# A change to a kernel

A Trainium2 kernel in Tile. Each change is traced through the code before it is run; then its result is given, and at the end why.

## The inputs

From the reference program:

~~~python
D_MODEL = 1024
BATCH = 1
SEQ = 1024
DEPTH = 1
D_MIX = D_MODEL
D_SSM = D_MIX // 2
SSM_GROUP = 16
N_SSM_GROUPS = D_SSM // SSM_GROUP
SSM_STATE = 64
N_DIR = 2
D_FOURIER = D_MIX - D_SSM
N_FOURIER_HEADS = 4
FOURIER_HEAD_DIM = D_FOURIER // N_FOURIER_HEADS
D_FF = 2816
CONV_WIDTH = 3
RMS_EPS = 1e-6
DT_MIN = 1e-3
DT_MAX = 1e-1
kernel_name = "hymba_style_s5_fnet_convffn_encoder"
_drawn_inputs = setup_inputs
def setup_inputs(seed: int = 0) -> dict:
    key = jax.random.key(seed)
    ks = jax.random.split(key, 24)
    f32 = jnp.float32
    G, P, H = N_SSM_GROUPS, SSM_STATE, SSM_GROUP
    def nrm(k, shape, scale):
        return jax.random.normal(k, shape, f32) * scale
    x = jax.random.normal(ks[0], (BATCH, SEQ, D_MODEL), f32)
    g_mix = 1.0 + nrm(ks[1], (DEPTH, D_MODEL), 0.02)
    w_in = nrm(ks[2], (DEPTH, D_MODEL, D_MIX), D_MODEL ** -0.5)
    ssm_lam_re = -0.5 * jnp.exp(nrm(ks[3], (DEPTH, N_DIR, G, P), 0.05))
    n_idx = jnp.arange(P, dtype=f32)
    ssm_lam_im = math.pi * n_idx + nrm(ks[4], (DEPTH, N_DIR, G, P), 0.01)
    ssm_log_dt = jax.random.uniform(ks[5], (DEPTH, N_DIR, G), f32,
                                    math.log(DT_MIN), math.log(DT_MAX))
    b_scale = (2.0 * H) ** -0.5
    ssm_b_re = nrm(ks[6], (DEPTH, N_DIR, G, P, H), b_scale)
    ssm_b_im = nrm(ks[7], (DEPTH, N_DIR, G, P, H), b_scale)
    c_scale = P ** -0.5
    ssm_c_re = nrm(ks[8], (DEPTH, N_DIR, G, H, P), c_scale)
    ssm_c_im = nrm(ks[9], (DEPTH, N_DIR, G, H, P), c_scale)
    ssm_d = nrm(ks[10], (DEPTH, D_SSM), 1.0)
    w_glu = nrm(ks[11], (DEPTH, D_SSM, D_SSM), D_SSM ** -0.5)
    b_glu = nrm(ks[12], (DEPTH, D_SSM), 0.02)
    w_fourier = nrm(ks[13], (DEPTH, N_FOURIER_HEADS, FOURIER_HEAD_DIM, FOURIER_HEAD_DIM),
                    FOURIER_HEAD_DIM ** -0.5)
    w_out = nrm(ks[14], (DEPTH, D_MIX, D_MODEL), D_MIX ** -0.5)
    g_ffn = 1.0 + nrm(ks[15], (DEPTH, D_MODEL), 0.02)
    w_up = nrm(ks[16], (DEPTH, D_MODEL, 2 * D_FF), D_MODEL ** -0.5)
    conv_w = nrm(ks[17], (DEPTH, CONV_WIDTH, 2 * D_FF), CONV_WIDTH ** -0.5)
    conv_b = nrm(ks[18], (DEPTH, 2 * D_FF), 0.02)
    w_down = nrm(ks[19], (DEPTH, D_FF, D_MODEL), D_FF ** -0.5)
    g_final = 1.0 + nrm(ks[20], (D_MODEL,), 0.02)
    return {
        "x": x, "g_mix": g_mix, "w_in": w_in,
        "ssm_lam_re": ssm_lam_re, "ssm_lam_im": ssm_lam_im, "ssm_log_dt": ssm_log_dt,
        "ssm_b_re": ssm_b_re, "ssm_b_im": ssm_b_im, "ssm_c_re": ssm_c_re, "ssm_c_im": ssm_c_im,
        "ssm_d": ssm_d, "w_glu": w_glu, "b_glu": b_glu, "w_fourier": w_fourier,
        "w_out": w_out, "g_ffn": g_ffn, "w_up": w_up, "conv_w": conv_w, "conv_b": conv_b,
        "w_down": w_down, "g_final": g_final,
    }
def setup_inputs(seed=0):
    import zlib
    import numpy as np
    out = dict(_drawn_inputs(seed))
    spreads = {}
    factors = {'g_mix': 4.707,
     'ssm_lam_re': 8.0,
     'b_glu': 8.0,
     'g_ffn': 4.033,
     'conv_b': 4.046,
     'g_final': 2.95}
    for name, (base, spread) in spreads.items():
        noise = np.random.default_rng([zlib.crc32(name.encode()), seed]).standard_normal(out[name].shape)
        drawn = base * np.exp(spread * noise) if base else spread * noise
        out[name] = __import__('jax').numpy.asarray(drawn.astype(out[name].dtype))
    for name, factor in factors.items():
        out[name] = (out[name] * factor).astype(out[name].dtype)
    return out
~~~

## The kernel

This version passes the check below.

~~~python
import math
from contextlib import ExitStack
import numpy as np
import concourse.bass as bass
import concourse.tile as tile
from concourse import mybir
from concourse.masks import make_identity
from concourse._compat import with_exitstack
F32 = mybir.dt.float32
F32R = mybir.dt.float32r
I32 = mybir.dt.int32
BF16 = mybir.dt.bfloat16
AF = mybir.ActivationFunctionType
ALU = mybir.AluOpType
PSUM = bass.MemoryType.PSUM
DRAM = bass.MemoryType.DRAM
P = 128
L = 1024
D = 1024
NS = 8
NCH = 128
D_FF = 2816
NFF = D_FF // P
G = 32
EPS = 1e-6
MAGIC = 12582912.0
LA = 3
NBM = 4
NTM = 2
NWP = 5
NSPLIT = 9
NTAB = 1026
NT4 = 9
def bc(ap, axis, n):
    ap = ap.unsqueeze(axis)
    shape = list(ap.shape)
    shape[axis] = n
    return ap.broadcast_to(shape)
@with_exitstack
def encoder_block(
    ctx: ExitStack,
    tc: tile.TileContext,
    x, g_mix, w_in, lam_re, lam_im, log_dt, b_re, b_im, c_re, c_im,
    d_skip, w_glu, b_glu, w_four, w_out, g_ffn, w_up, conv_w, conv_b,
    w_down, g_final, hdft, dtab, alt, dmask, out,
    dbg=None,
):
    nc = tc.nc
    V, A, PE, GP = nc.vector, nc.scalar, nc.tensor, nc.gpsimd
    ps = ctx.enter_context(tc.tile_pool(name="ps", bufs=4, space=PSUM))
    dram = ctx.enter_context(tc.tile_pool(name="dram", bufs=1, space=DRAM))
    const = ctx.enter_context(tc.tile_pool(name="const", bufs=1))
    outer = ctx.enter_context(tc.tile_pool(name="outer", bufs=1))
    chain = {}
    last_mm = [None]
    def bank(name):
        return ps.tile([P, 512], F32, name=name, tag="bank_a")
    def bank2(name):
        return ps.tile([P, 512], F32, name=name, tag="bank_b")
    def after(ins, prev):
        tc.add_manual_dep(
            ins.ins, prev.ins.name,
            mybir.DependencyInfo(mybir.DependencyClass.NoSync, mybir.DependencyReason.DATA),
            reason="issue order",
        )
    def mm(o, lhsT, rhs, start, stop, key=None):
        i = PE.matmul(o, lhsT, rhs, start=start, stop=stop)
        last_mm[0] = i
        if key is not None:
            if key in chain:
                after(i, chain[key])
            chain[key] = i
        return i
    def t4(name, dt=F32, shape=(P, 1024)):
        return outer.tile(list(shape), dt, name=name, tag="t4", bufs=NT4)
    ident = const.tile([P, P], F32, name="ident")
    make_identity(nc, ident)
    def gbc(src, t, prev=None):
        i = nc.sync.dma_start(t, src.partition_broadcast(P))
        if prev is not None:
            after(i, prev)
        A.activation(t, t, AF.Copy, scale=-1.0 / 8192.0)
        return t
    def split(dst_hi, dst_lo, src):
        A.activation(dst_hi, src, AF.Copy)
        return V.tensor_sub(dst_lo, src, dst_hi.bitcast(F32))
    st_chain = []
    def st_load(i):
        if st_chain:
            after(i, st_chain[-1])
        st_chain.append(i)
    def load_split(src, a, name, w=None):
        st = outer.tile([P, 512], F32, name=name + "_st", tag="st", bufs=3)
        sv = st.rearrange("p (a b) -> p a b", a=a) if a > 1 else st
        st_load(nc.sync.dma_start(sv, src))
        if w is None:
            w = outer.tile([P, 2, 512], F32R, name=name, tag="wp", bufs=NWP)
        split(w[:, 0], w[:, 1], st)
        return w.rearrange("p t (a b) -> p t a b", a=a) if a > 1 else w
    def load_cols(src, c0, name):
        v = src[:, c0:c0 + P].rearrange("(k p) c -> p k c", p=P)
        return [load_split(v[:, 4 * i:4 * i + 4], 4, f"{name}_{i}") for i in range(2)]
    def rstd_of(ss, name):
        v = const.tile([P, 1], F32, name=name + "_v", tag="rs_v", bufs=2)
        V.tensor_scalar(v, ss, 1.0 / D, EPS, ALU.mult, ALU.add)
        y = const.tile([P, 1], F32, name=name + "_y", tag="rs_y", bufs=2)
        t = const.tile([P, 1], F32, name=name + "_t", tag="rs_t", bufs=2)
        V.tensor_scalar(y.bitcast(I32), v.bitcast(I32), -0.5, float(0x5F3759DF), ALU.mult, ALU.add)
        for c in (-3.0, -12.0, -768.0):
            V.scalar_tensor_tensor(t, y, v, y, ALU.mult, ALU.mult)
            V.scalar_tensor_tensor(y, t, c, y, ALU.add, ALU.mult)
        return y
    def normed(src, gb, name, alloc):
        ss = const.tile([P, 1], F32, name=name + "_ss", tag="ss", bufs=2)
        hg = alloc(name + "_hg")
        xs = alloc(name + "_xs")
        GP.tensor_mul(hg, src, gb)
        A.activation(xs, src, AF.Square, accum_out=ss)
        r = rstd_of(ss, name)
        return hg, xs, r
    def norm_transpose(src, gb, s, xh, xl, name, alloc):
        hg, xs, r = normed(src, gb, name, alloc)
        V.tensor_scalar(xs, hg, r, None, ALU.mult)
        return transposed(xs, s, xh, xl, name)
    def transposed(xs, s, xh, xl, name):
        for hf in range(2):
            pt = bank2(f"{name}_pt{hf}")
            for k in range(4):
                PE.transpose(pt[:, k * P:(k + 1) * P], xs[:, (4 * hf + k) * P:(4 * hf + k + 1) * P], ident)
            pv = pt.rearrange("p (k t) -> p k t", k=4)
            oh = xh[:, 4 * hf:4 * hf + 4, s * P:(s + 1) * P]
            ol = xl[:, 4 * hf:4 * hf + 4, s * P:(s + 1) * P]
            A.activation(oh, pv, AF.Copy)
            last = V.tensor_sub(ol, pv, oh.bitcast(F32))
        return last
    def proj(w, xh, xl, name, ns=(0, 1)):
        pp = {n: bank(f"{name}_{n}") for n in ns}
        for k in range(8):
            for wi, xx in ((0, xh), (0, xl), (1, xh)):
                for n in ns:
                    mm(pp[n], w[k // 4][:, wi, k % 4], xx[:, k, n * 512:(n + 1) * 512],
                       start=(k == 0 and wi == 0 and xx is xh), stop=(k == 7 and wi == 1))
        return pp
    xv = x[0].rearrange("(c s) d -> s c d", s=NS)
    ov = out.rearrange("o (c s) d -> (o s) c d", s=NS)
    s5 = tc.tile_pool(name="s5", bufs=1)
    sp = s5.__enter__()
    def q(name, shape=(P, G), dt=F32, tag="q", bufs=13):
        return sp.tile(list(shape), dt, name=name, tag=tag, bufs=bufs)
    def keep(name, shape=(P, G), dt=F32):
        return sp.tile(list(shape), dt, name=name)
    NG = 2
    NB = G // NG
    W = 130
    xh = outer.tile([P, 8, L], F32R, name="xh", tag="x32", bufs=2)
    xl = outer.tile([P, 8, L], F32R, name="xl", tag="x32", bufs=2)
    xrs = [t4(f"xr{s}") for s in range(NS)]
    nc.sync.dma_start(xrs[0], xv[0])
    gm = gbc(g_mix[0], t4("gm"))
    def norm1(s):
        xr = xrs[s]
        ss = const.tile([P, 1], F32, name=f"n1_{s}_ss", tag="ss", bufs=2)
        junk = q(f"n1_{s}_sq", (P, D), BF16, tag="t3", bufs=1)
        A.activation(junk, xr, AF.Square, accum_out=ss)
        r = rstd_of(ss, f"n1_{s}")
        if s == 0:
            V.scalar_tensor_tensor(xr, xr, r, gm, ALU.mult, ALU.mult)
        else:
            GP.tensor_mul(xr, xr, gm)
            A.activation(xr[:, 0:512], xr[:, 0:512], AF.Copy, scale=r)
            V.tensor_scalar(xr[:, 512:1024], xr[:, 512:1024], r, None, ALU.mult)
        transposed(xr, s, xh, xl, f"n1_{s}")
    for s in range(1, 4):
        nc.sync.dma_start(xrs[s], xv[s])
    for s in range(4):
        norm1(s)
    win = {}
    def load_win(ct):
        win[ct] = load_cols(w_in[0], ct * P, f"win{ct}")
    load_win(0)
    for s in range(4, NS):
        nc.sync.dma_start(xrs[s], xv[s])
    load_win(1)
    prow = outer.tile([G, 512], F32, name="prow", tag="st", bufs=3)[:, 0:384].rearrange("g (a n) -> g a n", a=3)
    nc.sync.dma_start(prow[:, 0].rearrange("g (d p) -> g d p", d=2), lam_re[0].rearrange("d g p -> g d p"))
    nc.sync.dma_start(prow[:, 1].rearrange("g (d p) -> g d p", d=2), lam_im[0].rearrange("d g p -> g d p"))
    ldt = sp.tile([G, 2], F32, name="ldt")
    nc.sync.dma_start(ldt, log_dt[0].rearrange("d g -> g d"))
    rawb = keep("rawb", (P, NB, 2, NG, 16))
    rawc = keep("rawc", (P, NB, 2, NG, 16))
    for i, src in enumerate((b_re, b_im)):
        rt = outer.tile([P, 512], F32, name=f"rawb{i}_st", tag="st", bufs=3)
        for d in range(2):
            nc.sync.dma_start(rt[d * 64:(d + 1) * 64].rearrange("p (g h) -> p g h", g=G),
                              src[0, d].rearrange("g p h -> p g h"))
        A.activation(rawb[:, :, i].rearrange("p b g h -> p b (g h)"), rt.rearrange("p (b n) -> p b n", b=NB), AF.Copy)
    for s in range(4, NS):
        norm1(s)
    V.tensor_copy(prow[:, 2].rearrange("g (d p) -> g d p", d=2), bc(ldt, 2, 64))
    pp = bank2("pp")
    for i in range(3):
        PE.transpose(pp[:, i * G:(i + 1) * G], prow[:, i], ident[:G, :G])
    prm = keep("prm", (P, 3, G))
    V.tensor_copy(prm.rearrange("p a g -> p (a g)"), pp[:, :3 * G])
    lre, lim = prm[:, 0], prm[:, 1]
    for i, src in enumerate((c_re, c_im)):
        rt = outer.tile([P, 512], F32, name=f"rawc{i}_st", tag="st", bufs=3)
        rv = rt.rearrange("p (c d n) -> p c d n", c=4, d=2)
        for d in range(2):
            nc.sync.dma_start(rv[:, :, d], src[0, d].rearrange("(c g) h n -> (g h) c n", c=4))
        pb = bank2(f"praw{i}")
        for c in range(4):
            PE.transpose(pb[:, c * P:(c + 1) * P], rv[:, c].rearrange("p d n -> p (d n)"), ident)
        A.activation(rawc[:, :, i].rearrange("p b g h -> p b (g h)"), pb.rearrange("p (b n) -> p b n", b=NB),
                     AF.Copy, scale=(-1.0 if i else 1.0))
    def exp_acc(z, name):
        zc = q(name + "_zc")
        V.tensor_scalar(zc, z, -104.0, 100.0, ALU.max, ALU.min)
        n = q(name + "_n")
        V.tensor_scalar(n, zc, 1.4426950408889634, MAGIC, ALU.mult, ALU.add)
        V.tensor_scalar(n, n, MAGIC, None, ALU.subtract)
        r = q(name + "_r")
        V.scalar_tensor_tensor(r, n, -0.693145751953125, zc, ALU.mult, ALU.add)
        V.scalar_tensor_tensor(r, n, -1.42860682030941723212e-6, r, ALU.mult, ALU.add)
        p = q(name + "_p")
        V.tensor_scalar(p, r, 1.0 / 5040.0, None, ALU.mult)
        for k in (6, 5, 4, 3, 2, 1):
            V.scalar_tensor_tensor(p, p, 1.0 / math.factorial(k), r, ALU.add, ALU.mult)
        V.tensor_scalar(n, n, -127.0, 128.0, ALU.max, ALU.min)
        e = q(name + "_e", dt=I32)
        V.tensor_scalar(e, n, 127.0, 8388608.0, ALU.add, ALU.mult)
        V.scalar_tensor_tensor(p, p, 1.0, e.bitcast(F32), ALU.add, ALU.mult)
        return p
    dt = exp_acc(prm[:, 2], "dt")
    av = q("av")
    V.tensor_mul(av, lre, dt)
    th = q("th")
    V.tensor_mul(th, lim, dt)
    er = exp_acc(av, "er")
    kk = q("kk")
    V.tensor_scalar(kk, th, 1.0 / math.pi, MAGIC, ALU.mult, ALU.add)
    V.tensor_scalar(kk, kk, MAGIC, None, ALU.subtract)
    rr = q("rr")
    V.scalar_tensor_tensor(rr, kk, -3.140625, th, ALU.mult, ALU.add)
    V.scalar_tensor_tensor(rr, kk, -9.67502593994140625e-4, rr, ALU.mult, ALU.add)
    V.scalar_tensor_tensor(rr, kk, -1.509957990978376432e-7, rr, ALU.mult, ALU.add)
    hk = q("hk")
    V.tensor_scalar(hk, kk, 0.5, None, ALU.mult)
    hr = q("hr")
    V.tensor_scalar(hr, hk, MAGIC, None, ALU.add)
    V.tensor_scalar(hr, hr, MAGIC, None, ALU.subtract)
    V.tensor_sub(hk, hk, hr)
    V.tensor_mul(hk, hk, hk)
    sg = q("sg")
    V.tensor_scalar(sg, hk, -8.0, 1.0, ALU.mult, ALU.add)
    zz = q("zz")
    V.tensor_mul(zz, rr, rr)
    sn = q("sn")
    V.tensor_scalar(sn, zz, 1.0 / math.factorial(13), None, ALU.mult)
    for k in (11, 9, 7, 5, 3):
        c = (1.0 if k % 4 == 1 else -1.0) / math.factorial(k)
        V.scalar_tensor_tensor(sn, sn, c, zz, ALU.add, ALU.mult)
    V.scalar_tensor_tensor(sn, sn, 1.0, rr, ALU.add, ALU.mult)
    V.tensor_mul(sn, sn, sg)
    cs = q("cs")
    V.tensor_scalar(cs, zz, -1.0 / math.factorial(14), None, ALU.mult)
    for k in (12, 10, 8, 6, 4, 2):
        c = (1.0 if k % 4 == 0 else -1.0) / math.factorial(k)
        V.scalar_tensor_tensor(cs, cs, c, zz, ALU.add, ALU.mult)
    V.scalar_tensor_tensor(cs, cs, 1.0, sg, ALU.add, ALU.mult)
    pw = t4("pw", shape=(P, 4, 8, G))
    pwr, pwi, ta, tb = (pw[:, i] for i in range(4))
    V.tensor_mul(pwr[:, 0], er, cs)
    V.tensor_mul(pwi[:, 0], er, sn)
    def cmul(eng, outr, outi, ar, ai, br_, bi_, ta, tb):
        eng.tensor_mul(ta, ar, br_)
        eng.tensor_mul(tb, ai, bi_)
        eng.tensor_sub(outr, ta, tb)
        eng.tensor_mul(ta, ar, bi_)
        eng.tensor_mul(tb, ai, br_)
        eng.tensor_add(outi, ta, tb)
    for n in (1, 2, 4):
        cmul(V, pwr[:, n:2 * n], pwi[:, n:2 * n], pwr[:, 0:n], pwi[:, 0:n],
             bc(pwr[:, n - 1], 1, n), bc(pwi[:, n - 1], 1, n), ta[:, :n], tb[:, :n])
    den = q("den")
    V.tensor_mul(den, lre, lre)
    d2 = q("d2")
    V.tensor_mul(d2, lim, lim)
    V.tensor_add(den, den, d2)
    rec = q("rec")
    V.reciprocal(rec, den)
    V.tensor_mul(d2, den, rec)
    V.tensor_scalar(d2, d2, -1.0, 2.0, ALU.mult, ALU.add)
    V.tensor_mul(rec, rec, d2)
    qr = q("qr")
    V.tensor_mul(qr, lre, rec)
    qi = q("qi")
    V.scalar_tensor_tensor(qi, lim, -1.0, rec, ALU.mult, ALU.mult)
    lm1 = q("lm1")
    V.tensor_scalar(lm1, pwr[:, 0], -1.0, None, ALU.add)
    fr = q("fr")
    fi = q("fi")
    cmul(V, fr, fi, lm1, pwi[:, 0], qr, qi, ta[:, 0], tb[:, 0])
    r8 = keep("r8")
    V.tensor_mul(r8, er, er)
    V.tensor_mul(r8, r8, r8)
    V.tensor_mul(r8, r8, r8)
    ec, es = cs, sn
    for j in range(3):
        e2, s2 = q(f"e2_{j}"), q(f"s2_{j}")
        cmul(V, e2, s2, ec, es, ec, es, ta[:, 0], tb[:, 0])
        ec, es = e2, s2
    V.tensor_mul(ta[:, 0], ec, ec)
    V.tensor_mul(tb[:, 0], es, es)
    V.tensor_add(ta[:, 0], ta[:, 0], tb[:, 0])
    V.tensor_scalar(ta[:, 0], ta[:, 0], -0.5, 1.5, ALU.mult, ALU.add)
    V.tensor_mul(ec, ec, ta[:, 0])
    V.tensor_mul(es, es, ta[:, 0])
    ecn = q("ecn")
    V.tensor_scalar(ecn, es, -1.0, None, ALU.mult)
    gst = keep("gst", (P, 8, NB, 3, NG))
    pst = keep("pst", (P, 8, NB, 3, NG))
    w1t = keep("w1t", (P, NB, 2, NG, 16))
    w2t = keep("w2t", (P, NB, 3, NG, 8))
    def part(a, i):
        return a[:, :, :, i]
    def grp(a):
        return a.rearrange("p s (b g) -> p s b g", g=NG)
    def place(dst, src, fwd):
        for i in range(2):
            for half, r in ((slice(0, 64), fwd), (slice(64, 128), not fwd)):
                A.activation(part(dst, i)[half], grp(src[i][half, ::-1] if r else src[i][half]), AF.Copy)
    gt = t4("gt", shape=(P, 4, 8, G))
    gr_, gi_ = gt[:, 0], gt[:, 1]
    for o, f in ((gr_, fr), (gi_, fi)):
        V.tensor_copy(o[:, 0], f)
    cmul(V, gr_[:, 1:8], gi_[:, 1:8], pwr[:, 0:7], pwi[:, 0:7], bc(fr, 1, 7), bc(fi, 1, 7), gt[:, 2, 0:7], gt[:, 3, 0:7])
    place(gst, (gr_, gi_), True)
    pt_ = t4("pt", shape=(P, 4, 8, G))
    cmul(V, pt_[:, 0], pt_[:, 1], pwr, pwi, bc(ec, 1, 8), bc(ecn, 1, 8), pt_[:, 2], pt_[:, 3])
    place(pst, (pt_[:, 0], pt_[:, 1]), False)
    A.activation(part(gst, 2), part(gst, 0), AF.Copy)
    A.activation(part(pst, 2), part(pst, 0), AF.Copy)
    V.tensor_scalar(es[64:128], es[64:128], -1.0, None, ALU.mult)
    def pair(a):
        return a.rearrange("p (b g) -> p b g", g=NG)
    cur = (ec, es)
    for wt_, lv in ((w1t, 4), (w2t, 3)):
        wr, wi = wt_[:, :, 0], wt_[:, :, 1]
        GP.memset(wr[:, :, :, 0], 1.0)
        GP.memset(wi[:, :, :, 0], 0.0)
        for j in range(lv):
            n = 1 << j
            tw = q(f"tw{lv}_{j}", (P, 2, NB, NG, 8), tag="t3", bufs=1)
            cmul(GP, wr[:, :, :, n:2 * n], wi[:, :, :, n:2 * n], wr[:, :, :, :n], wi[:, :, :, :n],
                 bc(pair(cur[0]), 3, n), bc(pair(cur[1]), 3, n), tw[:, 0, :, :, :n], tw[:, 1, :, :, :n])
            nx = (q(f"wc_{lv}_{j}"), q(f"ws_{lv}_{j}"))
            cmul(V, nx[0], nx[1], cur[0], cur[1], cur[0], cur[1], ta[:, 1], tb[:, 1])
            cur = nx
    GP.tensor_copy(w2t[:, :, 2], w2t[:, :, 0])
    dmk = keep("dmk", (P, 16))
    nc.sync.dma_start(dmk[96:128], dmask)
    scd = keep("scd", (P, 2, NG, W))
    scr = keep("scr", (P, NG, W))
    cbr = keep("cbr", (P, 8, 2, 16))
    cbi = keep("cbi", (P, 8, 2, 16))
    for t in (scd, scr, cbr, cbi):
        GP.memset(t, 0.0)
    def w_in_tile(ct, ns=(0, 1)):
        if ct not in win:
            load_win(ct)
        return proj(win[ct], xh, xl, f"pin{ct}", ns)
    udr = dram.tile([512, NS, NCH], F32, name="udr")
    vts = [None] * 4
    uts = {}
    def w_in_u(ct, ns=(0, 1)):
        pa = w_in_tile(ct, ns)
        if ct not in uts:
            uts[ct] = t4(f"ut{ct}")
        for n in ns:
            A.activation(uts[ct][:, n * 512:(n + 1) * 512], pa[n], AF.Copy)
        if 1 in ns:
            nc.sync.dma_start(udr[ct * P:(ct + 1) * P].rearrange("a s c -> a (s c)"), uts[ct])
    def w_in_v(h):
        pa = w_in_tile(4 + h)
        vts[h] = t4(f"vt{h}")
        for n in range(2):
            A.activation(vts[h][:, n * 512:(n + 1) * 512], pa[n], AF.Copy)
    class Batch:
        pass
    bs = [Batch() for _ in range(NB)]
    cts = [Batch() for _ in range(4)]
    def load_u(ct):
        u = sp.tile([P, 8, NCH], F32, name=f"u{ct}", tag="u", bufs=2)
        for s in range(NS):
            nc.sync.dma_start(
                u[s * 16:(s + 1) * 16],
                udr[ct * P:(ct + 1) * P, s].rearrange("(g h) c -> h g c", h=16),
            )
        cts[ct].u = u
    def t2(name):
        return q(name, (P, 2 * NG * P), tag="t2", bufs=2)
    def prep_ct(ct):
        for dst, i in ((cbr, 0), (cbi, 1)):
            for d in range(2):
                hs = slice(64 * d, 64 * d + 64)
                GP.tensor_copy(
                    dst[hs, :, d].rearrange("p (b g) h -> p b g h", g=NG),
                    rawc[hs, 4 * ct:4 * ct + 4, i])
        cts[ct].kf = q(f"kf{ct}", (P, 8, 16), tag="kf", bufs=1)
        cts[ct].kb = q(f"kb{ct}", (P, 8, 16), tag="kb", bufs=1)
    def slots(a, b, swap=0):
        return bc(a[:, :, b, swap:swap + 2].rearrange("p s i g -> p (i g) s"), 3, 16)
    def heads(a, b):
        return bc(a[:, b].rearrange("p i g h -> p (i g) h"), 2, 8)
    def prep(b):
        c, ct, sb = bs[b], b // 4, b % 4
        if sb == 0:
            prep_ct(ct)
        bt = q(f"bt{b}", (P, 2, NG, 8, 16), tag="bt", bufs=1)
        for i, op in ((0, ALU.subtract), (1, ALU.add)):
            m = t2(f"b{b}_{i}").rearrange("p (n s h) -> p n s h", n=2 * NG, s=8)
            V.tensor_mul(m, slots(gst, b, i), heads(rawb, b))
            V.tensor_tensor(bt[:, i], m[:, 0:NG], m[:, NG:2 * NG], op)
        c.bm = q(f"bm{b}", (P, 2, NG, P), tag="bm", bufs=NBM)
        pt = bank2(f"pbm{b}")
        btv = bt.rearrange("p i g s h -> p (i g) (s h)")
        for n in range(2 * NG):
            PE.transpose(pt[:, n * P:(n + 1) * P], btv[:, n], ident)
        A.activation(c.bm.rearrange("p i g n -> p (i g n)"), pt, AF.Copy)
        pk = bank2(f"pk{b}")
        for g in range(NG):
            for i, cc in ((0, cbr), (1, cbi)):
                mm(pk[:, g * 32:(g + 1) * 32], btv[:, i * NG + g],
                   cc[:, NG * sb + g].rearrange("p d h -> p (d h)"), start=(i == 0), stop=(i == 1), key=f"pk{b}")
        pkv = pk[:, :NG * 32].rearrange("p (g d h) -> p g d h", g=NG, d=2)
        A.activation(cts[ct].kf[:, NG * sb:NG * sb + NG], pkv[:, :, 0], AF.Copy)
        A.activation(cts[ct].kb[:, NG * sb:NG * sb + NG], pkv[:, :, 1], AF.Copy)
        if sb == 3:
            toeplitz(ct)
    def toeplitz(ct):
        kf, kb = cts[ct].kf, cts[ct].kb
        dd = q(f"dd{ct}", (P, 8, 16), tag="dd", bufs=1)
        GP.memset(dd[96:128], 0.0)
        nc.sync.dma_start(dd[112:128], kb[0:16])
        ds_ = q(f"ds{ct}", (P, 8, 16), tag="ds", bufs=1)
        nc.sync.dma_start(ds_[96:128].rearrange("p g h -> p (g h)"), d_skip[0, ct * P:(ct + 1) * P].partition_broadcast(32))
        V.tensor_mul(ds_[96:128], ds_[96:128], bc(dmk[96:128], 1, 8))
        V.tensor_add(dd[96:128], dd[96:128], ds_[96:128])
        V.tensor_add(kf[96:128], kf[96:128], dd[96:128])
        kd = dram.tile([240, P], F32, name=f"kd{ct}")
        nc.sync.dma_start(kd[P:240], kb[16:P].rearrange("p g h -> p (g h)"))
        nc.sync.dma_start(kd[0:P], kf.rearrange("p g h -> p (g h)"))
        tm = q(f"tm{ct}", (P, 8, 8, 16), tag="tm", bufs=NTM)
        nc.sync.dma_start(tm[:, ::-1].rearrange("p t g h -> p t (g h)"),
                          bass.AP(kd.tensor, kd.offset, [[P, P], [16 * P, 8], [1, P]]))
        cts[ct].tm = tm
    def tables(b):
        c = bs[b]
        c.wt = q(f"wt{b}", (P, 2, NG, 8, 16), tag="wt", bufs=2)
        for i, op in ((0, ALU.subtract), (1, ALU.add)):
            m = q(f"w{b}_{i}", (P, 2 * NG, 8, 16), tag="t3", bufs=1)
            GP.tensor_mul(m, bc(w1t[:, b].rearrange("p i g n -> p (i g) n"), 2, 8),
                          bc(w2t[:, b, i:i + 2].rearrange("p i g n -> p (i g) n"), 3, 16))
            GP.tensor_tensor(c.wt[:, i], m[:, 0:NG], m[:, NG:2 * NG], op)
        c.cm = q(f"cm{b}", (P, 2, NG, 8, 16), tag="cm", bufs=2)
        for i in range(2):
            m = q(f"c{b}_{i}", (P, 2 * NG, 8, 16), tag="t3", bufs=1)
            GP.tensor_mul(m, slots(pst, b, i), heads(rawc, b))
            if i == 0:
                GP.tensor_add(c.cm[:, 0], m[:, 0:NG], m[:, NG:2 * NG])
            else:
                GP.tensor_sub(c.cm[:, 1], m[:, NG:2 * NG], m[:, 0:NG])
    def states(b):
        c, ct, sb = bs[b], b // 4, b % 4
        pst_ = bank2(f"ps{b}")
        for i in range(2):
            for g in range(NG):
                n = i * NG + g
                c.s_last = PE.matmul(pst_[:, n * P:(n + 1) * P], c.bm[:, i, g], cts[ct].u[:, NG * sb + g],
                                     start=True, stop=True)
        A.activation(scr[:, :, 1:129], bc(r8[:, NG * b:NG * b + NG], 2, NCH), AF.Copy)
        sv = pst_.rearrange("p (i g c) -> p i g c", i=2, g=NG)
        wv = c.wt.rearrange("p i g j n -> p i g (j n)")
        for i in range(2):
            m = t2(f"r{b}_{i}").rearrange("p (i g c) -> p i g c", i=2, g=NG)
            V.tensor_mul(m, sv, wv if i == 0 else wv[:, ::-1])
            if i == 0:
                V.tensor_add(scd[:, 0, :, 1:129], m[:, 0], m[:, 1])
            else:
                V.tensor_sub(scd[:, 1, :, 1:129], m[:, 1], m[:, 0])
        n = 2 * NG * W
        so = q(f"so{b}", (P, 2 + n), tag="so", bufs=1)
        m = NG * W
        rf = scr.rearrange("p g w -> p (g w)")
        for i in range(2):
            df = scd[:, i].rearrange("p g w -> p (g w)")
            V.tensor_tensor_scan(so[0:64, 2 + i * m:2 + i * m + m], rf[0:64], df[0:64], 0.0, ALU.mult, ALU.add)
            V.tensor_tensor_scan(so[64:128, i * m:i * m + m][:, ::-1], rf[64:128, ::-1], df[64:128, ::-1], 0.0,
                                 ALU.mult, ALU.add)
        xs = so[:, 2:2 + n].rearrange("p (i g w) -> p i g w", i=2, g=NG)[:, :, :, :NCH]
        c.yy = q(f"yy{b}", (P, 2, NG, NCH), tag="yy", bufs=2)
        for i, op in ((0, ALU.subtract), (1, ALU.add)):
            m = t2(f"x{b}_{i}").rearrange("p (i g c) -> p i g c", i=2, g=NG)
            V.tensor_mul(m, xs, wv if i == 0 else wv[:, ::-1])
            V.tensor_tensor(c.yy[:, i], m[:, 0], m[:, 1], op)
    def outputs(b):
        c, ct, sb = bs[b], b // 4, b % 4
        if sb == 0:
            cts[ct].ys = q(f"ys{ct}", (P, 8, 8, 16), tag="ys", bufs=1)
        ys = cts[ct].ys
        py = bank2(f"py{b}")
        for g in range(NG):
            o = py[:, g * P:(g + 1) * P]
            m = mm(o, cts[ct].u[:, NG * sb + g], cts[ct].tm[:, :, NG * sb + g], start=True, stop=False, key=f"py{b}")
            if g == 0 and b + 1 < NB and hasattr(bs[b + 1], "s_last"):
                after(m, bs[b + 1].s_last)
            for i in range(2):
                mm(o, c.yy[:, i, g], c.cm[:, i, g].rearrange("p t h -> p (t h)"),
                   start=False, stop=(i == 1), key=f"py{b}")
        A.activation(ys[:, :, NG * sb:NG * sb + NG].rearrange("p t g h -> p g t h"),
                     py[:, :NG * P].rearrange("p (g t h) -> p g t h", g=NG, t=8), AF.Copy)
        if sb == 3:
            gelu_out(ct)
    def gelu_out(ct):
        z = t4(f"z{ct}")
        for hf in range(2):
            pt = bank2(f"pyt{ct}_{hf}")
            for t in range(4):
                PE.transpose(pt[:, t * P:(t + 1) * P], cts[ct].ys[:, 4 * hf + t].rearrange("p g h -> p (g h)"), ident)
            A.activation(z[:, hf * 512:(hf + 1) * 512], pt, AF.Gelu_apprx_tanh)
        cts[ct].z = z
    def s5_step(b):
        if b + LA < NB:
            prep(b + LA)
        if b + 1 < NB:
            tables(b + 1)
        states(b)
        if b > 0:
            outputs(b - 1)
        if b in (4, 8):
            load_u(1 + b // 4)
    for n in range(2):
        for ct in range(2):
            w_in_u(ct, (n,))
    load_u(0)
    load_u(1)
    for b in range(LA):
        prep(b)
    tables(0)
    w_in_u(2)
    w_in_u(3)
    s5_step(0)
    for h in range(4):
        w_in_v(h)
        s5_step(h + 1)
    fw = outer.tile([P, 8192], F32R, name="fw", tag="x32", bufs=2)
    yf = outer.tile([P, 4, 2, L], F32R, name="yf", tag="x32", bufs=2)
    NT = 2 * 2 * NTAB
    tab = fw[:, 0:NT].rearrange("p (t a n) -> p t a n", t=2, a=2)
    pq = fw[:, NT:NT + 2048].rearrange("p (t q a d) -> p t q a d", t=2, q=4, a=2)
    p256 = fw[0:1, NT + 2048:NT + 3072].rearrange("p (t h d) -> p t h d", t=2, h=4)
    altr = fw[0:1, NT + 3072:NT + 3072 + 258]
    for c in range(9):
        n = min(512, NT - 512 * c)
        ft = outer.tile([P, 512], F32, name=f"ft{c}", tag="st", bufs=3)
        i = nc.sync.dma_start(ft[:, :n], dtab[:, 512 * c:512 * c + n])
        if c == 0:
            after(i, last_mm[0])
        st_load(i)
        A.activation(fw[:, 512 * c:512 * c + n], ft[:, :n], AF.Copy)
    ft = outer.tile([P, 512], F32, name="ft9", tag="st", bufs=3)
    st_load(nc.sync.dma_start(ft[0:1, :258], alt))
    A.activation(altr, ft[0:1, :258], AF.Copy)
    hd = t4("hd", shape=(P, 2, 128))
    nc.sync.dma_start(hd, hdft)
    wf = t4("wf", shape=(P, 4, 128))
    nc.sync.dma_start(wf, w_four[0].rearrange("h c d -> c h d"))
    m12 = t4("m12", shape=(P, 2, 4, 128))
    for i in range(2):
        pm = bank(f"pm{i}")
        PE.matmul(pm, hd[:, i], wf.rearrange("p h d -> p (h d)"), start=True, stop=True)
        A.activation(m12[:, i].rearrange("p h d -> p (h d)"), pm, AF.Copy)
    a256 = const.tile([P, 4], F32, name="a256")
    def fourier_head(h):
        v = vts[h].rearrange("p (s c) -> p s c", s=NS)
        vv = t4(f"vv{h}", shape=(P, 2, 8, 64))
        ve, vo = vv[:, 0], vv[:, 1]
        for o, op in ((ve, ALU.add), (vo, ALU.subtract)):
            V.tensor_tensor(o[:, 1:8], v[:, 1:8, 0:64], v[:, 7:0:-1, 127:63:-1], op)
            V.tensor_tensor(o[:, 0, 1:64], v[:, 0, 1:64], v[:, 0, 127:64:-1], op)
        cb = t4(f"cb{h}", shape=(P, 4, 8, 32))
        for qq, (o, op) in enumerate(((ve, ALU.add), (ve, ALU.subtract), (vo, ALU.subtract), (vo, ALU.add))):
            V.tensor_tensor(cb[:, qq, 1:8], o[:, 1:8, 0:32], o[:, 7:0:-1, 63:31:-1], op)
            V.tensor_tensor(cb[:, qq, 0, 1:32], o[:, 0, 1:32], o[:, 0, 63:32:-1], op)
            if qq < 2:
                V.tensor_tensor(cb[:, qq, 0, 0:1], v[:, 0, 0:1], v[:, 0, 64:65], op)
        V.memset(cb[:, 2, 0, 0:1], 0.0)
        V.tensor_copy(cb[:, 3, 0, 0:1], vo[:, 0, 32:33])
        V.tensor_copy(a256[:, h:h + 1], ve[:, 0, 32:33])
        for half in range(2):
            pb = bank(f"pq{h}_{half}")
            pbv = pb.rearrange("p (q a d) -> p q a d", q=2, a=2)
            for q2 in range(2):
                for a in range(2):
                    PE.matmul(
                        pbv[:, q2, a],
                        cb[:, 2 * half + q2, 4 * a:4 * a + 4].rearrange("p s c -> p (s c)"),
                        m12[:, half, h], start=True, stop=True)
            split(pq[:, 0, 2 * half:2 * half + 2], pq[:, 1, 2 * half:2 * half + 2], pbv)
        pr = bank(f"p256_{h}")
        PE.matmul(pr[0:1, 0:128], a256[:, h:h + 1], m12[:, 0, h], start=True, stop=True)
        split(p256[:, 0, h], p256[:, 1, h], pr[0:1, 0:128])
        y = t4(f"yfs{h}", shape=(P, NS, NCH))
        for par in range(2):
            col = (0, 514)[par]
            ne = (258, 256)[par]
            pe_ = bank(f"pe{h}_{par}")
            po_ = bank(f"po{h}_{par}")
            qe, qo = (0, 2) if par == 0 else (1, 3)
            for dst, qq, c0, n in ((po_, qo, col + ne, 256), (pe_, qe, col, ne)):
                first = True
                for a in range(2):
                    for pi, ti in ((0, 0), (0, 1), (1, 0)):
                        last = a == 1 and pi == 1 and not (par == 0 and dst is pe_)
                        mm(dst[:, :n], pq[:, pi, qq, a], tab[:, ti, a, c0:c0 + n], start=first, stop=last)
                        first = False
                if par == 0 and dst is pe_:
                    mm(dst[:, :n], p256[:, 0, h], altr, start=False, stop=False)
                    mm(dst[:, :n], p256[:, 1, h], altr, start=False, stop=True)
            yl = y[:, par::2, 0:64]
            A.activation(yl, po_[:, :256].rearrange("p (s c) -> p s c", s=4), AF.Copy)
            ev = pe_[:, :256].rearrange("p (s c) -> p s c", s=4)
            if par == 0:
                V.tensor_add(y[:, 6:0:-2, 127:63:-1], ev[:, 1:4], yl[:, 1:4])
                V.tensor_add(y[:, 0, 127:64:-1], ev[:, 0, 1:64], yl[:, 0, 1:64])
                V.tensor_copy(y[:, 0, 64:65], pe_[:, 256:257])
            else:
                V.tensor_add(y[:, 7::-2, 127:63:-1], ev, yl)
            V.tensor_sub(yl, ev, yl)
        return split(yf[:, h, 0], yf[:, h, 1], y.rearrange("p s c -> p (s c)"))
    for h in range(4):
        fourier_head(h) if h < 3 else None
        s5_step(5 + h)
    four_end = fourier_head(3)
    zf = outer.tile([P, 4, 2, L], F32R, name="zf", tag="x32", bufs=2)
    def zsplit(ct):
        return split(zf[:, ct, 0], zf[:, ct, 1], cts[ct].z)
    pend_z = [ct for ct in range(4) if hasattr(cts[ct], "z")]
    for ct in pend_z:
        zsplit(ct)
    for b in range(9, NB):
        s5_step(b)
        for ct in range(3):
            if ct not in pend_z and hasattr(cts[ct], "z"):
                zsplit(ct)
                pend_z.append(ct)
    outputs(NB - 1)
    s5_end = zsplit(3)
    s5.__exit__(None, None, None)
    fp = ctx.enter_context(tc.tile_pool(name="fp", bufs=1))
    def pg4(name):
        return fp.tile([P, L], F32R, name=name, tag="pg", bufs=8)
    def wd_tile(name):
        return fp.tile([P, 2, 512], F32R, name=name, tag="wd", bufs=4)
    def cv_tile(name):
        return fp.tile([P, L], F32, name=name, tag="cv", bufs=4)
    crow = t4("crow", shape=(48, 4, P))
    for k in range(3):
        nc.sync.dma_start(crow[0:NFF * 2, k], conv_w[0, k].rearrange("(j p) -> j p", p=P))
    nc.sync.dma_start(crow[0:NFF * 2, 3], conv_b[0].rearrange("(j p) -> j p", p=P))
    brow = t4("brow", shape=(4, P))
    nc.sync.dma_start(brow, b_glu[0].rearrange("(j p) -> j p", p=P))
    pc = bank("pc")
    for k in range(4):
        PE.transpose(pc[:, k * 44:(k + 1) * 44], crow[0:44, k], ident[:44, :44])
    PE.transpose(pc[:, 176:180], brow, ident[:4, :4])
    cw = const.tile([P, 180], F32, name="cw")
    V.tensor_copy(cw, pc[:, :180])
    hs_, h_dma = [], []
    for s in range(NS):
        ht = t4(f"h{s}")
        h_dma.append(nc.sync.dma_start(ht, xv[s]))
        after(h_dma[s], four_end if s < 3 else s5_end)
        hs_.append(ht)
    gf = gbc(g_ffn[0], t4("gf"), s5_end)
    def w_out_bottom():
        for n in range(2):
            wo = [w_out_block(1, n, k) for k in range(4)]
            for s in range(NS):
                w_out_rows(yf_k, wo, s, n)
    def w_out_block(part, n, k, dst=None):
        r0 = part * 512 + k * P
        return load_split(w_out[0][r0:r0 + P, n * 512:(n + 1) * 512], 1, f"wo{part}_{n}_{k}", dst)
    def w_out_rows(yk, wo, s, n):
        po = bank(f"pwo_{n}_{s}")
        first = True
        for k in range(4):
            for yi, wi in ((0, 0), (0, 1), (1, 0)):
                i = mm(po, yk(k, yi)[:, s * P:(s + 1) * P], wo[k][:, wi], start=first,
                       stop=(k == 3 and yi == 1))
                if first:
                    after(i, h_dma[s])
                first = False
        hv = hs_[s][:, n * 512:(n + 1) * 512]
        V.tensor_add(hv, hv, po)
    def yf_k(k, i):
        return yf[:, k, i]
    def ys_k(k, i):
        return yss[k][i]
    w_out_bottom()
    wg = [load_split(w_glu[0][k * P:(k + 1) * P], 1, f"wg{k}") for k in range(4)]
    yss = []
    for m in range(4):
        ysm = [pg4(f"ysm{m}_0"), pg4(f"ysm{m}_1")]
        for n in range(2):
            pg = bank(f"pg{m}_{n}")
            ns_ = slice(n * 512, (n + 1) * 512)
            first = True
            for k in range(4):
                for wi, zi in ((0, 0), (0, 1), (1, 0)):
                    mm(pg, wg[k][:, wi, m * P:(m + 1) * P], zf[:, k, zi, ns_],
                       start=first, stop=(k == 3 and wi == 1))
                    first = False
            sgm = fp.tile([P, 512], F32, name=f"sgm{m}_{n}", tag="cv", bufs=4)
            A.activation(sgm, pg, AF.Sigmoid, bias=cw[:, 176 + m:177 + m])
            zs = fp.tile([P, 512], F32, name=f"zs{m}_{n}", tag="cv", bufs=4)
            V.tensor_add(zs, zf[:, m, 0, ns_].bitcast(F32), zf[:, m, 1, ns_].bitcast(F32))
            V.tensor_mul(sgm, sgm, zs)
            split(ysm[0][:, ns_], ysm[1][:, ns_], sgm)
        yss.append(ysm)
    wo = [[w_out_block(0, n, k, wd_tile(f"wot{n}_{k}") if n else None) for k in range(4)] for n in range(2)]
    x2h = outer.tile([P, 8, L], F32R, name="x2h", tag="x32", bufs=2)
    x2l = outer.tile([P, 8, L], F32R, name="x2l", tag="x32", bufs=2)
    for s in range(NS):
        for n in range(2):
            w_out_rows(ys_k, wo[n], s, n)
        n2_end = norm_transpose(hs_[s], gf, s, x2h, x2l, f"n2_{s}", cv_tile)
    GS = 2
    NGR = NFF // GS
    def conv(pp, ct, name):
        cv = cv_tile(name)
        a = [pp[i] for i in range(2)]
        w0, w1, w2, b = (cw[:, k * 44 + ct:k * 44 + ct + 1] for k in range(4))
        for i in range(2):
            A.activation(cv[:, i * 512:(i + 1) * 512], a[i], AF.Identity, bias=b, scale=w1)
        def tap(lo, hi, src, w):
            V.scalar_tensor_tensor(cv[:, lo:hi], src, w, cv[:, lo:hi], ALU.mult, ALU.add)
        tap(128, 640, a[0], w0)
        tap(0, 384, a[0][:, 128:512], w2)
        tap(896, 1023, a[0][:, 1:128], w2)
        tap(640, 1024, a[1][:, 0:384], w0)
        tap(1, 128, a[1][:, 384:511], w0)
        tap(384, 896, a[1], w2)
        return cv
    def up_pair(j):
        wg_ = load_cols(w_up[0], j * P, f"wug{j}")
        pg = proj(wg_, x2h, x2l, f"pug{j}")
        wv_ = load_cols(w_up[0], D_FF + j * P, f"wuv{j}")
        pv = proj(wv_, x2h, x2l, f"puv{j}")
        cg = conv(pg, j, f"cg{j}")
        cv = conv(pv, NFF + j, f"cv{j}")
        A.activation(cg, cg, AF.Gelu_apprx_tanh)
        V.tensor_mul(cg, cg, cv)
        at = [pg4(f"act{j}_0"), pg4(f"act{j}_1")]
        split(at[0], at[1], cg)
        wd = [load_split(w_down[0][j * P:(j + 1) * P, n * 512:(n + 1) * 512], 1, f"wd{j}_{n}", wd_tile(f"wd{j}_{n}"))
              for n in range(2)]
        return at, wd
    def down(acts, last):
        for s in range(NS):
            for n in range(2):
                pd = bank2(f"pd{s}_{n}")
                first = True
                for i, (at, wd) in enumerate(acts):
                    for ai, wi in ((0, 0), (0, 1), (1, 0)):
                        mm(pd, at[ai][:, s * P:(s + 1) * P], wd[n][:, wi],
                           start=first, stop=(i == len(acts) - 1 and ai == 1))
                        first = False
                hv = hs_[s][:, n * 512:(n + 1) * 512]
                V.tensor_add(hv, hv, pd)
            if last:
                o, sq, r = normed(hs_[s], gl, f"n3_{s}", cv_tile)
                A.activation(o, o, AF.Copy, scale=r)
                nc.sync.dma_start(ov[s], o)
    gl = gbc(g_final, t4("gl"), n2_end)
    pend = None
    for gr in range(NGR):
        cur_ = [up_pair(gr * GS)]
        if pend is not None:
            down(pend, False)
        for i in range(1, GS):
            cur_.append(up_pair(gr * GS + i))
        pend = cur_
    down(pend, True)
_INS = ['x', 'g_mix', 'w_in', 'ssm_lam_re', 'ssm_lam_im', 'ssm_log_dt', 'ssm_b_re', 'ssm_b_im', 'ssm_c_re',
        'ssm_c_im', 'ssm_d', 'w_glu', 'b_glu', 'w_fourier', 'w_out', 'g_ffn', 'w_up', 'conv_w', 'conv_b',
        'w_down', 'g_final']
_OUTS = [((1, 1024, 1024), 'float32')]
def _round12(a):
    b = np.ascontiguousarray(a, np.float32).view(np.uint32).astype(np.uint64)
    b = (b + 0x7FF + ((b >> 12) & 1)) & 0xFFFFF000
    return b.astype(np.uint32).view(np.float32)
def _constants():
    i = np.arange(128)
    ang = 2.0 * np.pi * (np.outer(i, i) % 128) / 128.0
    sc = 1.0 / math.sqrt(1024.0 * 128.0)
    hdft = np.stack([np.cos(ang) * sc, np.sin(ang) * sc], axis=1).astype(np.float32)
    s, c = np.meshgrid(np.arange(8), np.arange(32), indexing="ij")
    l = (8 * c + s).reshape(2, 128)
    kc = np.arange(64)
    ke = np.concatenate([8 * kc + s_ for s_ in (0, 2, 4, 6)])
    ko = np.concatenate([8 * kc + s_ for s_ in (1, 3, 5, 7)])
    def ang_of(l_, k_):
        return 2.0 * np.pi * ((l_[..., None] * k_) % 1024) / 1024.0
    kee = np.concatenate([ke, [512, 512]])
    ls = np.where(l == 0, 256, l)
    full = np.concatenate([np.cos(ang_of(l, kee)), np.sin(ang_of(l, ke)),
                           np.cos(ang_of(l, ko)), np.sin(ang_of(ls, ko))], axis=-1)
    full = full.transpose(1, 0, 2)
    hi = _round12(full.astype(np.float32))
    lo = _round12((full - hi).astype(np.float32))
    dtab = np.ascontiguousarray(np.stack([hi, lo], axis=1), np.float32).reshape(128, -1)
    alt = np.where((kee // 2) % 2 == 0, 1.0, -1.0).astype(np.float32)[None]
    dmask = np.concatenate([np.zeros((16, 16)), np.eye(16)]).astype(np.float32)
    return {"hdft": hdft, "dtab": dtab, "alt": alt, "dmask": dmask}
def kernel(**inputs):
    import numpy as _np
    import concourse.bacc as _bacc
    import concourse.tile as _tile
    from concourse import mybir as _mybir
    from concourse.bass_utils import run_bass_kernel_spmd as _run
    nc = _bacc.Bacc("TRN2", target_bir_lowering=False, num_devices=1)
    arrays, args = {}, []
    feeds = [(n, _np.ascontiguousarray(inputs[n])) for n in _INS] + list(_constants().items())
    for name, a in feeds:
        arrays[f"in_{name}_dram"] = a
        args.append(nc.dram_tensor(f"in_{name}_dram", a.shape, _mybir.dt.from_np(a.dtype), kind="ExternalInput").ap())
    for i, (shape, dtype) in enumerate(_OUTS):
        dt = _mybir.dt.from_np(_np.dtype(dtype))
        args.append(nc.dram_tensor(f"out_{i}_dram", shape, dt, kind="ExternalOutput").ap())
    with _tile.TileContext(nc, schedule_with_timeline_sim=True) as tc:
        encoder_block(tc, *args)
    r = _run(nc, [arrays], core_ids=[0])
    return r.results[0]["out_0_dram"]
~~~

## The check

Each version is built for the chip and then run in the instruction-level simulator with its race detector on. The run must end, and the outputs must be finite and agree with the reference within bounds. A version can fail by a data race, a semaphore race, a deadlock, NaN or inf, wrong values, a read of memory that it has not written, or a refusal by the build. The simulator fills memory that was never written with NaN and refuses most reads of bytes that still belong to an earlier tile. Tile gives a tile its slot at its first write; tiles of one tag take their slots in the order in which the code first writes them, while other ready work may be reordered; a deadlock over slots is found when the kernel is built.

## Change 1, to the kernel above

~~~diff
--- before.py
+++ after.py
@@ -157,6 +157,13 @@
     xrs = [t4(f"xr{s}") for s in range(NS)]
     nc.sync.dma_start(xrs[0], xv[0])
     gm = gbc(g_mix[0], t4("gm"))
+    prow = outer.tile([G, 512], F32, name="prow", tag="st", bufs=3)[:, 0:384].rearrange("g (a n) -> g a n", a=3)
+    nc.sync.dma_start(prow[:, 0].rearrange("g (d p) -> g d p", d=2), lam_re[0].rearrange("d g p -> g d p"))
+    nc.sync.dma_start(prow[:, 1].rearrange("g (d p) -> g d p", d=2), lam_im[0].rearrange("d g p -> g d p"))
+    ldt = sp.tile([G, 2], F32, name="ldt")
+    nc.sync.dma_start(ldt, log_dt[0].rearrange("d g -> g d"))
+    for s in range(1, 4):
+        nc.sync.dma_start(xrs[s], xv[s])
     def norm1(s):
         xr = xrs[s]
         ss = const.tile([P, 1], F32, name=f"n1_{s}_ss", tag="ss", bufs=2)
@@ -170,32 +177,17 @@
             A.activation(xr[:, 0:512], xr[:, 0:512], AF.Copy, scale=r)
             V.tensor_scalar(xr[:, 512:1024], xr[:, 512:1024], r, None, ALU.mult)
         transposed(xr, s, xh, xl, f"n1_{s}")
-    for s in range(1, 4):
-        nc.sync.dma_start(xrs[s], xv[s])
-    for s in range(4):
+    for s in range(0):
         norm1(s)
     win = {}
     def load_win(ct):
         win[ct] = load_cols(w_in[0], ct * P, f"win{ct}")
-    load_win(0)
-    for s in range(4, NS):
-        nc.sync.dma_start(xrs[s], xv[s])
-    load_win(1)
-    prow = outer.tile([G, 512], F32, name="prow", tag="st", bufs=3)[:, 0:384].rearrange("g (a n) -> g a n", a=3)
-    nc.sync.dma_start(prow[:, 0].rearrange("g (d p) -> g d p", d=2), lam_re[0].rearrange("d g p -> g d p"))
-    nc.sync.dma_start(prow[:, 1].rearrange("g (d p) -> g d p", d=2), lam_im[0].rearrange("d g p -> g d p"))
-    ldt = sp.tile([G, 2], F32, name="ldt")
-    nc.sync.dma_start(ldt, log_dt[0].rearrange("d g -> g d"))
-    rawb = keep("rawb", (P, NB, 2, NG, 16))
-    rawc = keep("rawc", (P, NB, 2, NG, 16))
-    for i, src in enumerate((b_re, b_im)):
-        rt = outer.tile([P, 512], F32, name=f"rawb{i}_st", tag="st", bufs=3)
-        for d in range(2):
-            nc.sync.dma_start(rt[d * 64:(d + 1) * 64].rearrange("p (g h) -> p g h", g=G),
-                              src[0, d].rearrange("g p h -> p g h"))
-        A.activation(rawb[:, :, i].rearrange("p b g h -> p b (g h)"), rt.rearrange("p (b n) -> p b n", b=NB), AF.Copy)
-    for s in range(4, NS):
-        norm1(s)
+    def w_in_load():
+        load_win(0)
+        for s in range(4, NS):
+            nc.sync.dma_start(xrs[s], xv[s])
+        load_win(1)
+    w_in_load()
     V.tensor_copy(prow[:, 2].rearrange("g (d p) -> g d p", d=2), bc(ldt, 2, 64))
     pp = bank2("pp")
     for i in range(3):
@@ -203,16 +195,6 @@
     prm = keep("prm", (P, 3, G))
     V.tensor_copy(prm.rearrange("p a g -> p (a g)"), pp[:, :3 * G])
     lre, lim = prm[:, 0], prm[:, 1]
-    for i, src in enumerate((c_re, c_im)):
-        rt = outer.tile([P, 512], F32, name=f"rawc{i}_st", tag="st", bufs=3)
-        rv = rt.rearrange("p (c d n) -> p c d n", c=4, d=2)
-        for d in range(2):
-            nc.sync.dma_start(rv[:, :, d], src[0, d].rearrange("(c g) h n -> (g h) c n", c=4))
-        pb = bank2(f"praw{i}")
-        for c in range(4):
-            PE.transpose(pb[:, c * P:(c + 1) * P], rv[:, c].rearrange("p d n -> p (d n)"), ident)
-        A.activation(rawc[:, :, i].rearrange("p b g h -> p b (g h)"), pb.rearrange("p (b n) -> p b n", b=NB),
-                     AF.Copy, scale=(-1.0 if i else 1.0))
     def exp_acc(z, name):
         zc = q(name + "_zc")
         V.tensor_scalar(zc, z, -104.0, 100.0, ALU.max, ALU.min)
@@ -366,6 +348,26 @@
     cbi = keep("cbi", (P, 8, 2, 16))
     for t in (scd, scr, cbr, cbi):
         GP.memset(t, 0.0)
+    for s in range(0, NS):
+        norm1(s)
+    rawb = keep("rawb", (P, NB, 2, NG, 16))
+    rawc = keep("rawc", (P, NB, 2, NG, 16))
+    for i, src in enumerate((b_re, b_im)):
+        rt = outer.tile([P, 512], F32, name=f"rawb{i}_st", tag="st", bufs=3)
+        for d in range(2):
+            nc.sync.dma_start(rt[d * 64:(d + 1) * 64].rearrange("p (g h) -> p g h", g=G),
+                              src[0, d].rearrange("g p h -> p g h"))
+        A.activation(rawb[:, :, i].rearrange("p b g h -> p b (g h)"), rt.rearrange("p (b n) -> p b n", b=NB), AF.Copy)
+    for i, src in enumerate((c_re, c_im)):
+        rt = outer.tile([P, 512], F32, name=f"rawc{i}_st", tag="st", bufs=3)
+        rv = rt.rearrange("p (c d n) -> p c d n", c=4, d=2)
+        for d in range(2):
+            nc.sync.dma_start(rv[:, :, d], src[0, d].rearrange("(c g) h n -> (g h) c n", c=4))
+        pb = bank2(f"praw{i}")
+        for c in range(4):
+            PE.transpose(pb[:, c * P:(c + 1) * P], rv[:, c].rearrange("p d n -> p (d n)"), ident)
+        A.activation(rawc[:, :, i].rearrange("p b g h -> p b (g h)"), pb.rearrange("p (b n) -> p b n", b=NB),
+                     AF.Copy, scale=(-1.0 if i else 1.0))
     def w_in_tile(ct, ns=(0, 1)):
         if ct not in win:
             load_win(ct)
~~~

### Trace

1. The diff, hunk by hunk.
 - Hunk 1: `prow` (pool `outer`, tag "st", bufs=3), its two parameter loads, `ldt` and its load move up to just after `gm`. The loads of `xrs[1..3]` follow them.
 - Hunk 2: `for s in range(4): norm1(s)` becomes `for s in range(0)`. `load_win(0)`, the loads of `xrs[4..7]` and `load_win(1)` go into `w_in_load()`, called at once. The `rawb`/`rawc` allocation, the `rawb` loads and `for s in range(4, NS): norm1(s)` leave this place.
 - Hunk 3: the `rawc` loads, their transposes (tag "bank_b") and copies leave.
 - Hunk 4: after the memsets of `scd, scr, cbr, cbi` come `for s in range(0, NS): norm1(s)`, then the `rawb` and `rawc` blocks.
 - Tags touched: "st" (3), "wp" (5), "t4" (9), "t3" (1), "x32" (2), "bank_b" (4), "ss" and "rs_*" (2 each).

2. `prow` and `ldt`. `V.tensor_copy(prow[:, 2]..., bc(ldt, 2, 64))` still follows the `ldt` load. The transposes read `prow[:, i]` for i = 0, 1, 2, that is 384 columns, all written by two DMAs and one copy. Writers and names match, and there is no unwritten read here.

3. Tag "st". First writes in code order are now prow, win0_0_st, win0_1_st, then win1_0_st and win1_1_st, later rawb0, rawb1, rawc0, rawc1. With 3 slots, prow holds one until the `pp` transposes. win1_0_st can take the slot of win0_0_st once `split` has read it. `pp` needs only `ident` and one of the four "bank_b" slots. Does prow wait on anything behind it? No: its readers need no slot of "st". Tag "wp" holds win0 and win1, four of its five slots. Both tags advance.

4. `rawb` and `rawc`. Are they read before they are written? Their readers are `prep_ct`, `prep` and `tables`, all called after the new place. The place of the `keep` calls changes no byte total. This closes.

5. Tag "t4", bufs=`NT4 = 9`. First writes in code order are xr0, gm, xr1, xr2, xr3, xr4, xr5, xr6, xr7. That is 8 + 1 = 9 tiles, so all nine slots are taken. The tenth is `pw = t4("pw", ...)`, first written by `V.tensor_mul(pwr[:, 0], er, cs)`. Which of the nine can be freed for it?
 - xr0 is read by `A.activation(junk, xr, AF.Square, accum_out=ss)`, rewritten by `V.scalar_tensor_tensor(xr, xr, r, gm, ...)`, and read by `transposed`, all in norm1(0).
 - xr1..xr7 have the same kind of accessors in norm1(1)..norm1(7).
 - gm is read by all eight calls.

 All these calls now stand after `pw` in the code. In the earlier code all eight stood before it, so `pw` took a slot of a tile already finished. `pw` now waits until at least norm1(0) has completed.

6. Question: is that alone a deadlock? Not necessarily. While `pw` waits for a slot, the instructions of norm1(0) may be scheduled ahead of it if they are ready. What norm1(0) needs is:
 - xr0 and gm, both loaded, and gm scaled.
 - "ss", "rs_v", "rs_y", "rs_t", which no tile between the old and new places uses.
 - "bank_b", where only `pp` comes before, and it drains.
 - xh and xl, the first two "x32" tiles, in two slots.
 - `junk = q(f"n1_{s}_sq", (P, D), BF16, tag="t3", bufs=1)`, which needs the only slot of "t3".

 So the question moves to "t3".

7. Tag "t3" in pool `s5`, one slot. The code now lies between the definition of norm1 and its first call, and it holds the loop `for wt_, lv in ((w1t, 4), (w2t, 3))` with `tw = q(f"tw{lv}_{j}", (P, 2, NB, NG, 8), tag="t3", bufs=1)`. First writes of "t3" in code order are tw4_0, tw4_1, tw4_2, tw4_3, tw3_0, tw3_1, tw3_2, then n1_0_sq, n1_1_sq and so on. Tiles of one tag are first written in code order, so n1_0_sq cannot have the slot until seven `tw` tiles have been written, read and released. Sizes agree (2048 bytes each), so only the order matters.

8. What does tw4_0 need? Its first write is the first product of `cmul(GP, ...)`: `eng.tensor_mul(ta, ar, br_)`, where `ta` is `tw[:, 0, :, :, :1]`, `ar` is the memset part of w1t, and `br_` is `bc(pair(cur[0]), 3, 1)`. `cur[0]` is `ec`. The three doublings run `cmul(V, e2, s2, ec, es, ec, es, ta[:, 0], tb[:, 0])`, with `ta` and `tb` slices 2 and 3 of `pw`. Afterwards `V.tensor_mul(ta[:, 0], ec, ec)` and `V.tensor_mul(ec, ec, ta[:, 0])` use `pw` again. So `ec` is a value computed through `pw`, and tw4_0 cannot be written before `pw` has a slot. Later trips also use `pw`: the squarings of `cur` write `ta[:, 1], tb[:, 1]`. The last, tw3_2, stands behind six such trips.

9. The cycle:
 - pw's first write waits for the release of one of xr0..xr7 or gm.
 - The release of any xr(s) waits for norm1(s), whose Square writes n1_s_sq. gm waits for all eight.
 - n1_0_sq, and every n1_s_sq behind it, waits for the "t3" slot behind tw4_0..tw3_2.
 - tw4_0 waits for `ec`, which waits for `pw`.

 Could another norm1 break it? norm1(1) to norm1(7) each write a `junk` of the same tag, later in the order still. Could `gt` or `pt_` supply a slot? They are "t4" tiles after `pw`. Could xr4..xr7 come later than `pw`? Their DMAs are in `w_in_load()`, which is called before it, so the nine slots are filled first. No reordering of ready work opens the cycle, because no member is ever ready.

10. Remaining places, briefly. The Gpsimd work on w1t stalls with the cycle. The `rawc` transposes take "bank_b" in a legal way. The operands keep their engines: GP touches SBUF only, and PSUM is read by A and V. No new operand kind appears.

11. Weighing. Steps 2, 3, 4 and 10 find no fault of values, coverage or legality. Step 9 finds a slot cycle between "t4" and "t3" that holds on every schedule and is met while slots are being assigned, before any data moves. The forecast is a deadlock over slots, found when the kernel is built.

Verdict before the run: it deadlocks (chance of passing: 3 in 100).

### Result

The version deadlocked.

~~~text
DeadlockException: Deadlock detected!
Tile dd1_1604 (needed by I-1605, InstMemset from kernel.py::446) is waiting for a slot of tag 'dd' of pool 's5' (bufs=1); all of that tag's slots are held by dd0_1072.
Tile ds1_1607 (needed by I-1608, InstDMACopy from kernel.py::449) is waiting for a slot of tag 'ds' of pool 's5' (bufs=1); all of that tag's slots are held by ds0_1075.
Tile pw_207 (needed by I-209, InstTensorTensor from kernel.py::256) is waiting for a slot of tag 't4' of pool 'outer' (bufs=9); all of that tag's slots are held by gm_85, xr0_76, xr1_77, xr2_78, xr3_79, xr4_80, xr5_81, xr6_82, xr7_83.
Tile win3_0_st_987 (needed by I-988, InstDMACopy from kernel.py::95) is waiting for a slot of tag 'st' of pool 'outer' (bufs=3); all of that tag's slots are held by rawc0_st_695, rawc1_st_704, win2_1_st_928.
Tile win2_1_930 (needed by I-931, InstActivation from kernel.py::85) is waiting for a slot of tag 'wp' of pool 'outer' (bufs=5); all of that tag's slots are held by win0_0_98, win0_1_103, win1_0_112, win1_1_117, win2_0_925.
If the tiles on a line above must be live at the same time, raise bufs= for their tag or give some of them another tag.
  line 844, in kernel: with _tile.TileContext(nc, schedule_with_timeline_sim=True) as tc:
~~~

## Trying a fix

Step 9 found it. pw_207, needed by I-209, is the tenth "t4" tile; gm_85 and xr0_76 to xr7_83 hold all nine slots. The n1_*_sq tiles need a tag outside "t3". Tag "t2" has two 2048-byte slots, first used by prep, after every norm1.

~~~diff
--- before.py
+++ after.py
@@ -168,5 +168,5 @@
         xr = xrs[s]
         ss = const.tile([P, 1], F32, name=f"n1_{s}_ss", tag="ss", bufs=2)
-        junk = q(f"n1_{s}_sq", (P, D), BF16, tag="t3", bufs=1)
+        junk = q(f"n1_{s}_sq", (P, D), BF16, tag="t2", bufs=2)
         A.activation(junk, xr, AF.Square, accum_out=ss)
         r = rstd_of(ss, f"n1_{s}")
~~~

With the Square output on "t2", norm1(0) needs nothing computed through pw, so xr0 can be released and pw takes its slot; gt and pt follow on xr1 and xr2. The byte total is unchanged: 1024 bf16 values fill the 2048 bytes of a "t2" slot. The remaining risk is a second fault in the moved parameter loads or the "st" order, which the recount finds acyclic, so a pass is likely. Chance of passing: 90 in 100.

The patched version passed the check.

The run confirms that taking `junk` off "t3" alone opens the cycle; which slots `pw`, `gt` and `pt_` took is not shown, and the patched version was not run on a chip. The patch cures the fault and keeps the whole change. It adds an order: the first writes of the "t2" tiles of `prep` now come behind those of the `junk` tiles. "need a tag outside" is too strong: the code also shows `tw` as a place to mend.

## Why change 1 failed

The deciding rule is stated with the check: tiles of one tag are first written in code order, so ready work cannot take a slot ahead of an earlier tile of its tag. The message prints no "t3" line. That fits a slot that is not held but cannot be given out of order. Before the change, all eight `norm1` calls stood ahead of both `pw` and `tw`.

On a chip. The build stops while the instructions are being ordered, so no program exists and nothing reaches a chip.

The trace in hindsight. Step 9 decided it, joining the full "t4" tag of step 5 to the "t3" order of steps 7 and 8. The message confirms only the "t4" half.

The recounts of steps 5, 7 and 8 hold: 8 + 1 tiles, seven `tw` tiles, 2048 bytes for `tw` and for `junk`, and six squarings of `cur` before tw3_2.

The patched version bears out the "t3" half, since it changes only the tag of `junk` and, with it, `bufs` from 1 to the 2 of "t2". No step rested on left-out lines.

To carry over. When calls are moved behind other code, list for every tag they share with that code the new order of first writes. Then check whether a tile now earlier in one tag needs, through its data, a slot of a second tag that only the moved calls release.
